# A change to a kernel

A Trainium2 kernel in Tile for eight cores. Each change is traced through the code before it is run; then its result is given, and at the end why.

## The inputs

From the reference program:

~~~python
D_MODEL = 1024
BATCH = 1
SEQ = 256
DEPTH = 1
RET_HEADS = 4
RET_DK = 128
RET_DV = 256
RET_QK = RET_HEADS * RET_DK
RET_V = RET_HEADS * RET_DV
RET_CHUNK = 128
MOBA_HEADS = 8
MOBA_DH = 128
MOBA_W = MOBA_HEADS * MOBA_DH
MOBA_BLOCK = 256
MOBA_TOPK = 3
MOBA_QCHUNK = 16
IN_WIDTHS = (RET_QK, RET_QK, RET_V, RET_V, MOBA_W, MOBA_W, MOBA_W, MOBA_W, D_MODEL, D_MODEL)
D_IN = sum(IN_WIDTHS)
NORM_EPS = 1e-6
kernel_name = "hybrid_retention_moba_gated"
_drawn_inputs = setup_float32
def setup_float32(seed: int = 0) -> dict:
    key = jax.random.key(0)
    ks = jax.random.split(key, 9)
    d = D_MODEL
    x = jax.random.normal(ks[0], (BATCH, SEQ, d), jnp.float32)
    ln_w = 1.0 + 0.02 * jax.random.normal(ks[1], (DEPTH, d), jnp.float32)
    w_in = jax.random.normal(ks[2], (DEPTH, d, D_IN), jnp.float32) * d ** -0.5
    ret_gn_w = 1.0 + 0.02 * jax.random.normal(ks[3], (DEPTH, RET_V), jnp.float32)
    w_ret_o = jax.random.normal(ks[4], (DEPTH, RET_V, d), jnp.float32) * RET_V ** -0.5
    w_moba_o = jax.random.normal(ks[5], (DEPTH, MOBA_W, d), jnp.float32) * MOBA_W ** -0.5
    w_out = jax.random.normal(ks[6], (DEPTH, d, d), jnp.float32) * d ** -0.5
    final_norm_w = 1.0 + 0.02 * jax.random.normal(ks[7], (d,), jnp.float32)
    return {"x": x, "ln_w": ln_w, "w_in": w_in, "ret_gn_w": ret_gn_w, "w_ret_o": w_ret_o,
            "w_moba_o": w_moba_o, "w_out": w_out, "final_norm_w": final_norm_w}
def setup_float32(seed=0):
    import zlib
    import numpy as np
    out = dict(_drawn_inputs(seed))
    spreads = {}
    factors = {'ln_w': 3.913, 'ret_gn_w': 8.0, 'final_norm_w': 2.867}
    for name, (base, spread) in spreads.items():
        noise = np.random.default_rng([zlib.crc32(name.encode()), seed]).standard_normal(out[name].shape)
        drawn = base * np.exp(spread * noise) if base else spread * noise
        out[name] = __import__('jax').numpy.asarray(drawn.astype(out[name].dtype))
    for name, factor in factors.items():
        out[name] = (out[name] * factor).astype(out[name].dtype)
    return out
def setup_inputs():
    return {k: jnp.asarray(v).astype(jnp.bfloat16) for k, v in setup_float32(0).items()}
~~~

## The kernel

This version passes the check below.

~~~python
import numpy as np
from concourse import mybir
import concourse.bass as bass
BF = mybir.dt.bfloat16
F32 = mybir.dt.float32
ACT = mybir.ActivationFunctionType
ALU = mybir.AluOpType
AX = mybir.AxisListType
ET = mybir.EngineType
GROUP = [list(range(8))]
EPS = 1e-6
CHUNKS = ((0, 0, 128), (1, 0, 64), (1, 64, 64))
DK_SCALE = 128.0 ** -0.5
NEG = -1e30
def input_shard_spec():
    eight = ("core_a", "core_b", "hbm")
    return {
        "w_ret_o": (None, None, eight),
        "w_moba_o": (None, None, eight),
        "w_out": (None, None, eight),
        "final_norm_w": (eight,),
    }
def _decays():
    par = np.zeros((8, 128, 4), np.float32)
    for core in range(4):
        for a in range(2):
            par[core, :, a] = 2.0 ** -(2 * core + a + 1)
        rate = -np.log1p(-(2.0 ** (-5.0 - core)))
        par[4 + core, :, 2] = rate
        par[4 + core, :, 3] = np.log(DK_SCALE) - 128.0 * rate
    return par
def kernel(tc, ins, outs):
    nc = tc.nc
    out = outs[0]
    x, w_in = ins["x"], ins["w_in"]
    par_d = nc.inline_tensor(_decays(), name="decays")
    with (
        tc.sbuf_pool(name="sb", bufs=1) as sb,
        tc.psum_pool(name="ps", bufs=6) as ps,
        tc.psum_pool(name="psg", bufs=2) as psg,
        tc.manual_schedule(engines={ET.PE, ET.Activation, ET.DVE, ET.SP}),
    ):
        def acc(shape=(128, 512), dt=F32, name="acc", pool=None):
            return (pool or ps).tile(list(shape), dt, name=name, tag="acc")
        def mm(o, l, r, start=True, stop=True):
            nc.tensor.matmul(o, l, r, start=start, stop=stop)
        xs = [sb.tile([128, 1024], BF, name=f"xs{t}") for t in range(2)]
        idn = sb.tile([128, 128], BF, name="idn")
        lnb = sb.tile([128, 8], BF, name="lnb")
        lnT = sb.tile([128, 8], F32, name="lnT")
        nc.sync.dma_start(out=xs[0][:], in_=x[0, 0:128, :])
        nc.sync.dma_start(out=lnb[:], in_=ins["ln_w"][0, :].rearrange("(p k) -> p k", k=8))
        nc.sync.dma_start(out=xs[1][:], in_=x[0, 128:256, :])
        nc.gpsimd.memset(idn[:], 1.0)
        nc.gpsimd.affine_select(
            out=idn[:], in_=idn[:], pattern=[[-1, 128]], compare_op=ALU.is_equal, fill=0.0, base=0, channel_multiplier=1
        )
        eps = sb.tile([128, 1], F32, name="eps")
        nc.vector.memset(eps[:], EPS)
        warm = sb.tile([128, 512], BF, name="warm")
        nc.vector.memset(warm[:], 0.0)
        ones = sb.tile([128, 128], BF, name="ones")
        nc.vector.memset(ones[:], 1.0)
        xq = [sb.tile([128, 128], BF, name=f"xq{t}") for t in range(2)]
        padt = sb.tile([128, 1], F32, name="padt")
        dummy = sb.tile([128, 1], F32, name="dummy")
        zall = [sb.tile([128, 9, 65], F32, name=f"zall{t}") for t in range(2)]
        for z_ in zall:
            nc.gpsimd.memset(z_[:, 8, 64:65], EPS)
        mhalf = sb.tile([128, 2], F32, name="mhalf")
        nc.gpsimd.memset(mhalf[:], -0.5)
        wA = sb.tile([128, 8, 256], BF, name="wA")
        act_id = nc.scalar.partition_id()
        act_col = (act_id % 4) * 256 + 1024 + ((7 - act_id) // 4) * 2048
        nc.scalar.dma_start(
            out=wA[:, 0:4, :], in_=w_in[0, :, bass.ds(act_col, 256)].rearrange("(p k) c -> p k c", k=8)[:, 0:4, :]
        )
        def rsqrt(o, i, add=None):
            if add is not None:
                nc.gpsimd.tensor_scalar(o, i, add, None, ALU.add)
                i = o
            nc.gpsimd.tensor_tensor(o, i, mhalf[:, 0 : o.shape[1]], ALU.pow)
        def table(func):
            nc.scalar.activation(dummy[:], eps[:], func)
        tabs = sb.tile([128, 512], F32, name="tabs")
        par = sb.tile([128, 4], F32, name="par")
        rel = sb.tile([128, 256], F32, name="rel")
        rel_m = sb.tile([128, 256], F32, name="rel_m")
        rel_r = sb.tile([128, 256], F32, name="rel_r")
        nc.gpsimd.iota(rel[:], pattern=[[-1, 256]], base=128, channel_multiplier=1, allow_small_or_imprecise_dtypes=True)
        for dst, step, fill, base in ((rel_m, -1, -NEG, 128), (rel_r, 1, NEG, 0)):
            nc.gpsimd.affine_select(
                out=dst[:],
                in_=rel[:],
                pattern=[[step, 256]],
                compare_op=ALU.is_ge,
                fill=fill,
                base=base,
                channel_multiplier=-step,
            )
        wB = sb.tile([128, 8, 256], BF, name="wB")
        wC = sb.tile([128, 8, 256], BF, name="wC")
        wD = sb.tile([128, 8, 256], BF, name="wD")
        wgr = sb.tile([128, 8, 128], BF, name="wgr")
        wgm = sb.tile([128, 8, 128], BF, name="wgm")
        wro = sb.tile([128, 4, 2, 128], BF, name="wro")
        wmo = sb.tile([128, 4, 2, 128], BF, name="wmo")
        wou = sb.tile([128, 8, 128], BF, name="wou")
        fnw = sb.tile([128, 128], BF, name="fnw")
        fnr = sb.tile([1, 128], BF, name="fnr")
        gnb = sb.tile([128, 2], BF, name="gnb")
        gnw = sb.tile([128, 2], F32, name="gnw")
        hT = sb.tile([128, 8, 256], BF, name="hT")
        ssq = sb.tile([128, 2], F32, name="ssq")
        msq = sb.tile([128, 2], F32, name="msq")
        hrst = sb.tile([128, 2], F32, name="hrst")
        rst = sb.tile([128, 2], F32, name="rst")
        junk = sb.tile([128, 1024], BF, name="junk")
        RB = sb.tile([128, 256], F32, name="RB")
        dg = sb.tile([128, 2, 2, 128], BF, name="dg")
        rhi = sb.tile([128, 2], BF, name="rhi")
        rlo = sb.tile([128, 2], F32, name="rlo")
        sg = sb.tile([128, 2, 256], F32, name="sg")
        mine = [sb.tile([128, t + 1, 2, 128 // (t + 1)], BF, name=f"mine{t}") for t in range(2)]
        every = [sb.tile([128, 8, 2, n], BF, name=f"every{i}") for i, (_, _, n) in enumerate(CHUNKS)]
        tg = sb.tile([128, 2, 256], F32, name="tg")
        ymine = [sb.tile([128, n], BF, name=f"ymine{i}") for i, (_, _, n) in enumerate(CHUNKS)]
        yall = [sb.tile([128, 8, 128], BF, name=f"yall{t}") for t in range(2)]
        zmine = [sb.tile([128, 65], F32, name=f"zmine{t}") for t in range(2)]
        def warmup(n, cols=512):
            pw = acc(name="pw")
            for i in range(n):
                mm(pw[:, 0:cols], warm[:, 0:128], warm[:, 0:cols])
        table(ACT.Tanh)
        warmup(5)
        for t in range(2):
            nc.scalar.activation(junk[:], xs[t][:], ACT.Square, scale=1.0 / 32, accum_out=ssq[:, t : t + 1])
        nc.vector.tensor_copy(lnT[:], lnb[:])
        for t, k0, k1 in ((0, 0, 4), (0, 4, 8), (1, 0, 4), (1, 4, 6), (1, 6, 8)):
            n = k1 - k0
            pt = acc((128, 512), BF, name="pt")
            xv = xs[t][:].rearrange("p (d k) -> p k d", k=8)
            for k in range(k0, k1):
                nc.tensor.transpose(pt[:, (k - k0) * 128 : (k - k0 + 1) * 128], xv[:, k, :], idn[:])
            if (t, k0) != (1, 6):
                nc.vector.tensor_tensor(
                    hT[:, k0:k1, t * 128 : (t + 1) * 128],
                    pt[:, 0 : n * 128].rearrange("p (k s) -> p k s", k=n),
                    lnT[:, k0:k1].unsqueeze(2).broadcast_to([128, n, 128]),
                    ALU.mult,
                )
            else:
                for k in range(k0, k1):
                    nc.scalar.activation(
                        hT[:, k, t * 128 : (t + 1) * 128],
                        pt[:, (k - k0) * 128 : (k - k0 + 1) * 128],
                        ACT.Copy,
                        scale=lnT[:, k : k + 1],
                    )
        nc.gpsimd.tensor_scalar(msq[:], ssq[:], EPS, None, ALU.add)
        rsqrt(rst[:], msq[:])
        nc.gpsimd.tensor_scalar(hrst[:], rst[:], 0.5, None, ALU.mult)
        nc.vector.tensor_copy(rhi[:], rst[:])
        nc.vector.tensor_tensor(rlo[:], rst[:], rhi[:], ALU.subtract)
        for i, r in enumerate((rst, rlo)):
            for t in range(2):
                nc.vector.tensor_scalar(dg[:, t, i, :], idn[:], r[:, t : t + 1], None, ALU.mult)
        def bcast_rstd():
            prb = acc((128, 256), name="prb", pool=psg)
            for t in range(2):
                for i in range(2):
                    mm(prb[:, t * 128 : (t + 1) * 128], ones[:], dg[:, t, i, :], start=(i == 0), stop=(i == 1))
            nc.scalar.activation(RB[:], prb[:], ACT.Copy)
        def wload(dst, col, n, k0=0, k1=8):
            src = w_in[0, :, bass.ds(col, n)].rearrange("(p k) c -> p k c", k=8)
            nc.sync.dma_start(out=dst[:, k0:k1, :], in_=src[:, k0:k1, :])
        def whalves(dst, col):
            wload(dst, col, 256, 0, 4)
            wload(dst, col, 256, 4, 8)
        sid = nc.sync.partition_id()
        p4 = sid % 4
        moba = (7 - sid) // 4
        b_col = p4 * 128 + moba * (p4 * 128 + 4096)
        c_col = p4 * 128 + 512 + moba * (p4 * 128 + 5632)
        d_col = p4 * 256 + 2048 + moba * 3072
        wload(wA, p4 * 256 + 1024 + moba * 2048, 256, 4, 8)
        whalves(wB, b_col)
        nc.sync.dma_start(out=par[:], in_=par_d[bass.ds(sid, 1), :, :].rearrange("a p c -> (a p) c"))
        whalves(wC, c_col)
        whalves(wD, d_col)
        nc.sync.dma_start(out=fnr[:], in_=ins["final_norm_w"][:].unsqueeze(0))
        nc.sync.dma_start(out=gnb[:], in_=ins["ret_gn_w"][0, bass.ds(p4 * 256, 256)].rearrange("(p c) -> p c", c=2))
        wload(wgr, sid * 128 + 7168, 128)
        wload(wgm, sid * 128 + 8192, 128)
        for dst, nm, pat in ((wro, "w_ret_o", "(h p c) n -> p h c n"), (wmo, "w_moba_o", "(h c p) n -> p h c n")):
            nc.sync.dma_start(out=dst[:], in_=ins[nm][0, :, :].rearrange(pat, p=128, c=2))
        def wou_load(k0, k1):
            src = ins["w_out"][0, :, :].rearrange("(k p) c -> p k c", p=128)
            nc.sync.dma_start(out=wou[:, k0:k1, :], in_=src[:, k0:k1, :])
        wou_load(0, 4)
        def projT(w, name, mid=None, pool=None):
            pp = acc((128, 256), name=name, pool=pool)
            mids = mid if isinstance(mid, dict) else {4: mid}
            for k in range(8):
                if mids.get(k) is not None:
                    mids[k]()
                mm(pp[:], w(k), hT[:, k, :], start=(k == 0), stop=(k == 7))
            return pp
        def cols(w, c0):
            return lambda k: w[:, k, c0 : c0 + 128]
        def projV(w, t, parts=1, mids={}):
            v = sb.tile([128, 256], BF, name=f"v{t}")
            n = 256 // parts
            for a in range(parts):
                pv = acc((128, n), name="pv")
                for k in range(8):
                    if (a, k) in mids:
                        mids[a, k]()
                    mm(
                        pv[:],
                        hT[:, k, t * 128 : (t + 1) * 128],
                        w[:, k, a * n : (a + 1) * n],
                        start=(k == 0),
                        stop=(k == 7),
                    )
                nc.scalar.activation(v[:, a * n : (a + 1) * n], pv[:], ACT.Copy, scale=rst[:, t : t + 1])
            return v
        def pad():
            nc.vector.memset(padt[0:1, 0:1], 0.0)
        def to_mine(t, c, src, other):
            def halves(a):
                return a.rearrange("p (h s) -> p h s", h=t + 1)
            nc.vector.tensor_tensor(mine[t][:, :, c, :], halves(src), halves(other), ALU.mult)
        def scaled(pp, name, dt=BF, s=None):
            o = sb.tile([128, 256], dt, name=name)
            if s is None:
                nc.vector.tensor_tensor(o[:], pp[:], RB[:], ALU.mult)
            else:
                nc.vector.scalar_tensor_tensor(o[:], pp[:], s, RB[:], ALU.mult, ALU.mult)
            return o
        def silu_a(pg, c):
            g = scaled(pg, f"g{c}", F32)
            th = sb.tile([128, 256], F32, name=f"th{c}")
            nc.scalar.activation(th[:], g[:], ACT.Tanh, scale=0.5)
            return g, th
        def silu_b(g, th, c):
            nc.vector.scalar_tensor_tensor(sg[:, c, :], th[:], 1.0, g[:], ALU.add, ALU.mult)
        def gate_proj(i, mid=None):
            return projT(cols((wgr, wgm)[i], 0), f"pgate{i}", mid, psg)
        def gate_act(pg, i):
            gs = scaled(pg, f"gs{i}", F32)
            if i == 0:
                nc.vector.memset(wou[0:1, 4, 0:1], 0.0)
            nc.scalar.activation(tg[:, i, :], gs[:], ACT.Tanh, scale=0.5)
        pid = nc.partition_id()
        for t in range(2):
            nc.gpsimd.tensor_scalar(xq[t][:], xs[t][:, bass.ds(pid * 128, 128)], 4.0, None, ALU.mult)
        with tc.If(pid < 4) as cmp:
            for a in range(2):
                nc.scalar.activation(tabs[:, a * 256 : (a + 1) * 256], rel_m[:], ACT.Copy, scale=par[:, a : a + 1])
            def scores(t):
                n = 128 * (t + 1)
                S = acc((128, 2, n), name="S")
                for a in range(2):
                    mm(S[:, a, :], qT[a][:, t * 128 : (t + 1) * 128], kT[a][:, 0:n])
                return S
            def softmax(S, t):
                n = 128 * (t + 1)
                nm = sb.tile([128, 2], F32, name=f"nm{t}")
                B = sb.tile([128, 2, n], F32, name=f"B{t}")
                for a in range(2):
                    nc.vector.tensor_tensor_reduce(
                        B[:, a, :],
                        S[:, a, :],
                        tabs[:, a * 256 + 256 - n : a * 256 + 256],
                        1.0,
                        -NEG,
                        ALU.add,
                        ALU.min,
                        nm[:, a : a + 1],
                    )
                P = sb.tile([128, 2, n], BF, name=f"P{t}")
                rs = sb.tile([128, 2], F32, name=f"rs{t}")
                for a in range(2):
                    nc.scalar.activation(
                        P[:, a, :], B[:, a, :], ACT.Exp, bias=nm[:, a : a + 1], scale=-1.0, accum_out=rs[:, a : a + 1]
                    )
                return P, rs
            def normdiag(rs, t):
                ri = sb.tile([128, 2], F32, name=f"ri{t}")
                nc.vector.reciprocal(ri[:], rs[:])
                di = sb.tile([128, 2, 128], BF, name=f"di{t}")
                for a in range(2):
                    nc.vector.tensor_scalar(di[:, a, :], idn[:], ri[:, a : a + 1], None, ALU.mult)
                return di
            def ptrans(P, di, t):
                PT = acc((128, 2, t + 1, 128), name="PT")
                for a in range(2):
                    for b in range(t + 1):
                        mm(PT[:, a, b, :], P[:, a, b * 128 : (b + 1) * 128], di[:, a, :])
                Ps = sb.tile([128, 2, t + 1, 128], BF, name=f"Ps{t}")
                nc.scalar.activation(Ps[:], PT[:], ACT.Copy)
                return Ps
            def pv_out(Ps, t, a):
                oT = acc((128, 128), name="oT")
                for b in range(t + 1):
                    mm(
                        oT[:],
                        v[b][:, a * 128 : (a + 1) * 128],
                        Ps[:, a, b, :],
                        start=(b == 0),
                        stop=(b == t),
                    )
                to_mine(t, a, oT[:], sg[:, a, t * 128 : (t + 1) * 128])
            pq0, pq1 = acc((128, 256), name="pq0"), acc((128, 256), name="pq1")
            for t in range(2):
                ts = slice(t * 128, (t + 1) * 128)
                for k0 in (0, 4):
                    for pq, c0 in ((pq0, 0), (pq1, 128)):
                        for k in range(k0, k0 + 4):
                            mm(pq[:, ts], wA[:, k, c0 : c0 + 128], hT[:, k, ts], start=(k == 0), stop=(k == 7))
            pk0 = projT(cols(wB, 0), "pk0", bcast_rstd)
            q0 = scaled(pq0, "mq0", s=-DK_SCALE)
            q1 = scaled(pq1, "mq1", s=-DK_SCALE)
            k0_ = scaled(pk0, "mk0")
            k1_ = scaled(projT(cols(wB, 128), "pk1"), "mk1")
            qT, kT = [q0, q1], [k0_, k1_]
            st = {}
            def all_scores():
                S0 = scores(0)
                st["p0"] = softmax(S0, 0)
                S1 = scores(1)
                st["p1"] = softmax(S1, 1)
            pg0 = projT(cols(wC, 0), "pg0", all_scores)
            (P0, rs0), (P1, rs1) = st["p0"], st["p1"]
            di0 = normdiag(rs0, 0)
            g0, th0 = silu_a(pg0, 0)
            pg1 = projT(cols(wC, 128), "pg1")
            Ps0 = ptrans(P0, di0, 0)
            g1, th1 = silu_a(pg1, 1)
            di1 = normdiag(rs1, 1)
            silu_b(g0, th0, 0)
            v = [projV(wD, 0, 2)]
            Ps1 = ptrans(P1, di1, 1)
            silu_b(g1, th1, 1)
            v.append(
                projV(wD, 1, 2, {(0, 2): lambda: pv_out(Ps0, 0, 0), (0, 7): lambda: pv_out(Ps0, 0, 1)})
            )
            pad()
            pgate = gate_proj(0, {1: lambda: pv_out(Ps1, 1, 0), 4: lambda: pv_out(Ps1, 1, 1)})
            gate_act(pgate, 0)
            gate_act(gate_proj(1), 1)
        with cmp.Else():
            v = [projV(wA, 0)]
            nc.scalar.activation(tabs[:, 0:256], rel_r[:], ACT.Exp, bias=par[:, 3:4], scale=par[:, 2:3])
            v.append(projV(wA, 1))
            pq = projT(cols(wB, 0), "pq", bcast_rstd)
            q = scaled(pq, "rq")
            kk = scaled(projT(cols(wC, 0), "pk"), "rk")
            A = []
            def inner():
                for b in range(2):
                    n = 256 - 128 * b
                    S = acc((128, 256), name="S")
                    mm(S[:, 0:n], kk[:, b * 128 : (b + 1) * 128], q[:, b * 128 : 256])
                    a_ = sb.tile([128, n], BF, name=f"A{b}")
                    nc.vector.tensor_tensor(a_[:], S[:, 0:n], tabs[:, 0:n], ALU.mult)
                    A.append(a_)
            def rawproj(w, t, mid, at=4):
                pv = acc((128, 256), name="pg")
                for k in range(8):
                    if k == at:
                        mid()
                    mm(pv[:], hT[:, k, t * 128 : (t + 1) * 128], w[:, k, :], start=(k == 0), stop=(k == 7))
                th = sb.tile([128, 256], F32, name=f"th{t}")
                nc.scalar.activation(th[:], pv[:], ACT.Tanh, scale=hrst[:, t : t + 1])
                return pv, th
            bs = sb.tile([128, 2, 6], F32, name="bs")
            mv = sb.tile([128, 2, 2], F32, name="mv")
            rsd = sb.tile([128, 2], F32, name="rsd")
            po = [acc((128, 256), name="po") for t in range(2)]
            def outputs():
                mm(po[0][:], A[0][:, 0:128], v[0][:])
                mm(po[1][:], A[0][:, 128:256], v[0][:], start=True, stop=False)
                mm(po[1][:], A[1][:], v[1][:], start=False, stop=True)
                for t in range(2):
                    nc.vector.bn_stats(bs[:, t, :], po[t][:])
                    nc.vector.bn_aggr(mv[:, t, :], bs[:, t, :])
                    nc.gpsimd.tensor_scalar(
                        rsd[:, t : t + 1], mv[:, t, 1:2], EPS, msq[:, t : t + 1], ALU.add, ALU.mult
                    )
                    rsqrt(rsd[:, t : t + 1], rsd[:, t : t + 1])
            u = [sb.tile([128, 256], F32, name=f"u{t}") for t in range(2)]
            on = [sb.tile([128, 256], BF, name=f"on{t}") for t in range(2)]
            dr = [sb.tile([128, 128], BF, name=f"dr{t}") for t in range(2)]
            def gated(t):
                pg, th = pgs[t]
                nc.vector.scalar_tensor_tensor(u[t][:], th[:], 1.0, pg[:], ALU.add, ALU.mult)
                nc.vector.scalar_tensor_tensor(on[t][:], po[t][:], mv[:, t, 0:1], u[t][:], ALU.subtract, ALU.mult)
            def flip(t):
                for c in range(2):
                    pT = acc((128, 128), name="pT")
                    mm(pT[:], on[t][:, c : c + 255 : 2], dr[t][:])
                    to_mine(t, c, pT[:], gnw[:, c : c + 1].broadcast_to([128, 128]))
            inner()
            pgs = [rawproj(wD, 0, outputs)]
            nc.gpsimd.tensor_copy(gnw[:], gnb[:])
            nc.scalar.activation(dr[0][:], idn[:], ACT.Copy, scale=rsd[:, 0:1])
            pgs.append(rawproj(wD, 1, lambda: None))
            nc.scalar.activation(dr[1][:], idn[:], ACT.Copy, scale=rsd[:, 1:2])
            gated(0)
            def first():
                nc.vector.scalar_tensor_tensor(u[1][:], pgs[1][1][:], 1.0, pgs[1][0][:], ALU.add, ALU.mult)
                pad()
                flip(0)
            pgate0 = gate_proj(0, {5: first})
            nc.vector.scalar_tensor_tensor(on[1][:], po[1][:], mv[:, 1, 0:1], u[1][:], ALU.subtract, ALU.mult)
            pgate1 = gate_proj(1, {5: lambda: flip(1)})
            warmup(7)
            gate_act(pgate0, 0)
            gate_act(pgate1, 1)
        wou_load(4, 8)
        with tc.collective(
            replica_groups=GROUP,
            shared_outs=[a[:] for a in every + yall] + [a[:, 0:8, :] for a in zall],
            sems=2 + 2 * len(CHUNKS),
        ) as cc:
            def allgather(i, dst, src, pat):
                inc = cc.remote_dma_broadcast_einops(dst, src, remote_sem=cc.sems[i], repeat=pat)
                cc.wait_inc(cc.sems[i], inc, acquire=[dst])
            for ci, (t, s0, n) in enumerate(CHUNKS):
                allgather(ci, every[ci][:], mine[t][:, s0 // n, :, :], "R p c s -> S p R c s")
            def combine(ci, t, s0, n, ys):
                nc.vector.tensor_tensor(ymine[ci][:], ys[0][:], ys[1][:], ALU.add)
                allgather(len(CHUNKS) + ci, yall[t][:, :, s0 : s0 + n], ymine[ci][:], "R p f -> S p R f")
            late = None
            for ci, (t, s0, n) in enumerate(CHUNKS):
                ys = []
                for i, w in enumerate((wro, wmo)):
                    pr = acc((128, n), name="pr")
                    for hh in range(4):
                        for c in range(2):
                            mm(
                                pr[:],
                                w[:, hh, c, :],
                                every[ci][:, (4 if i == 0 else 0) + hh, c, :],
                                start=(hh == 0 and c == 0),
                                stop=(hh == 3 and c == 1),
                            )
                    y = sb.tile([128, n], F32, name=f"y{ci}{i}")
                    nc.vector.scalar_tensor_tensor(
                        y[:], tg[:, i, t * 128 + s0 : t * 128 + s0 + n], 1.0, pr[:], ALU.add, ALU.mult
                    )
                    ys.append(y)
                    if late is not None:
                        combine(*late)
                        late = None
                late = (ci, t, s0, n, ys)
                if ci != 1:
                    combine(*late)
                    late = None
            table(ACT.Sqrt)
            pf = acc((128, 128), name="pf", pool=psg)
            mm(pf[:], ones[0:1, :], fnr[:])
            nc.scalar.activation(fnw[:], pf[:], ACT.Copy)
            for t in range(2):
                pz = acc((128, 128), name="pz")
                mm(pz[:], idn[:], xq[t][:], start=True, stop=False)
                for i in range(8):
                    mm(pz[:], yall[t][:, i, :], wou[:, i, :], start=False, stop=(i == 7))
                nc.vector.scalar_tensor_tensor(
                    zmine[t][:, 0:64].bitcast(BF), pz[:], 0.25, fnw[:], ALU.mult, ALU.mult
                )
                zj = sb.tile([128, 128], BF, name=f"zj{t}")
                nc.scalar.activation(zj[:], pz[:], ACT.Square, scale=1.0 / 128, accum_out=zmine[t][:, 64:65])
                allgather(2 * len(CHUNKS) + t, zall[t][:, 0:8, :], zmine[t][:], "R p f -> S p R f")
        fs = [sb.tile([128, 1], F32, name=f"fs{t}") for t in range(2)]
        fq = [sb.tile([128, 1], F32, name=f"fq{t}") for t in range(2)]
        fo = [sb.tile([128, 8, 128], BF, name=f"fo{t}") for t in range(2)]
        def total(t):
            nc.vector.tensor_reduce(fs[t][:], zall[t][:, :, 64], AX.X, ALU.add)
            nc.scalar.activation(fq[t][:], fs[t][:], ACT.Sqrt)
        def part(eng, t, q0, q1):
            o, i = fo[t][:, q0:q1, :], zall[t][:, q0:q1, 0:64].bitcast(BF)
            if eng is nc.vector:
                eng.tensor_scalar(o, i, fs[t][:], None, ALU.mult)
            else:
                eng.activation(o, i, ACT.Copy, scale=fs[t][:])
        total(0)
        for t in range(2):
            nc.vector.reciprocal(fs[t][:], fq[t][:])
            part(nc.vector, t, 0, 4)
            part(nc.scalar, t, 6, 8)
            if t == 0:
                total(1)
            part(nc.vector, t, 4, 6)
            for q in (0, 4):
                nc.sync.dma_start(
                    out=out[0, t * 128 : (t + 1) * 128, q * 128 : q * 128 + 512],
                    in_=fo[t][:, q : q + 4, :].rearrange("p q c -> p (q c)"),
                )
~~~

## The check

Each version is built for the chip and then run in the instruction-level simulator with its race detector on. The run must end, and the outputs must be finite and agree with the reference within bounds. A version can fail by a data race, a semaphore race, a deadlock, NaN or inf, wrong values, a read of memory that it has not written, or a refusal by the build. The simulator fills memory that was never written with NaN and refuses most reads of bytes that still belong to an earlier tile. Tile gives a tile its slot at its first write; tiles of one tag take their slots in the order in which the code first writes them, while other ready work may be reordered; a deadlock over slots is found when the kernel is built. The race detector takes semaphore waits and drains, with what follows from them, as order. Queue order serves between TensorE's matmuls and transposes, except in the row-tile case below; on another engine it does not order a compute instruction's write after an earlier compute instruction's read, whatever the distance. It also counts as data races, when nothing orders them, two engines on one PSUM bank and 32-partition quadrant, reads included; two matmuls from different row tiles of one tiling mode into one bank and quadrant; and two Pool instructions in which different Q7 cores both read or both write the same 16 partitions, the cores being counted from each operand's start partition. A wait on an engine's compute instruction covers its earlier compute instructions. Most reads of SBUF or PSUM bytes last written under another tensor's name are refused, padding included.

## Change 1, to the kernel above

~~~diff
--- before.py
+++ after.py
@@ -467,12 +467,19 @@
                 pz = acc((128, 128), name="pz")
                 mm(pz[:], idn[:], xq[t][:], start=True, stop=False)
                 for i in range(8):
-                    mm(pz[:], yall[t][:, i, :], wou[:, i, :], start=False, stop=(i == 7))
-                nc.vector.scalar_tensor_tensor(
+                    last = nc.tensor.matmul(pz[:], yall[t][:, i, :], wou[:, i, :], start=False, stop=(i == 7))
+                payload = nc.vector.scalar_tensor_tensor(
                     zmine[t][:, 0:64].bitcast(BF), pz[:], 0.25, fnw[:], ALU.mult, ALU.mult
                 )
                 zj = sb.tile([128, 128], BF, name=f"zj{t}")
-                nc.scalar.activation(zj[:], pz[:], ACT.Square, scale=1.0 / 128, accum_out=zmine[t][:, 64:65])
+                square = nc.scalar.activation(zj[:], pz[:], ACT.Square, scale=1.0 / 128, accum_out=zmine[t][:, 64:65])
+                tc.declare_no_dep(square.ins, payload.ins, reason="both only read pz")
+                tc.add_manual_dep(
+                    square.ins,
+                    last.ins.name,
+                    mybir.DependencyInfo(mybir.DependencyClass.Sync, mybir.DependencyReason.DATA),
+                    reason="square reads pz",
+                )
                 allgather(2 * len(CHUNKS) + t, zall[t][:, 0:8, :], zmine[t][:], "R p f -> S p R f")
         fs = [sb.tile([128, 1], F32, name=f"fs{t}") for t in range(2)]
         fq = [sb.tile([128, 1], F32, name=f"fq{t}") for t in range(2)]
~~~

### Trace

1. The diff has one hunk, inside `for t in range(2)` of the collective block.
 - `last = nc.tensor.matmul(...)` replaces `mm(...)`: same operands, same start and stop. It touches `pz` (tag "acc", pool `ps`), `yall[t]` and `wou`.
 - `payload = nc.vector.scalar_tensor_tensor(...)` only names the existing instruction, which reads `pz` and `fnw` and writes `zmine[t][:, 0:64]`.
 - `square = nc.scalar.activation(...)` only names the existing instruction, which reads `pz` and writes `zj` and `zmine[t][:, 64:65]`.
 - `tc.declare_no_dep(square.ins, payload.ins, ...)` takes away the edge from the square to the payload.
 - `tc.add_manual_dep(square.ins, last.ins.name, ... Sync ...)` adds an edge from the square to the last matmul.
 - No shape, tag, semaphore or buffer size changes.

2. Matmul call. `mm(o, l, r, start, stop)` calls `nc.tensor.matmul(o, l, r, start=start, stop=stop)`. The new line gives `pz[:], yall[t][:, i, :], wou[:, i, :], start=False, stop=(i == 7)`.
 - The group opens with `mm(pz[:], idn[:], xq[t][:], start=True, stop=False)`. Trip i=0 adds, i=4 adds, i=7 adds with stop set, and `last` then holds trip i=7.
 - For t=1 the name is rebound before it is used. The accumulation is unchanged, so this part is closed.

3. Could the square read `pz` before the sum is complete? With the payload edge gone, the square might have lost an order it inherited through the payload.
 - The manual edge names `last.ins.name`, of class Sync, so the square waits for matmul i=7 to complete.
 - The Trainium skill's tensor engine page says that matmuls start and complete in program order. The identity matmul and trips 0 to 6 are therefore covered too.
 - The edge points from the later instruction to the earlier one in both rounds, so it makes no cycle. The read after write on `pz` is closed by the new edge.

4. Do the two writes to `zmine[t]` collide? The tile is `[128, 65]` F32.
 - The payload writes columns 0 to 63, bytes 0 to 255 of each partition: 128 bf16 values through the bitcast.
 - The accumulator output goes to column 64, bytes 256 to 259.
 - The byte ranges are disjoint, so their order does not matter for the data. The all-gather source `zmine[t][:]` reads both ranges. Each writer stays recorded as a writer of its own range, and the removed pair edge is not one of the gather's edges. No unwritten byte is read.

5. Do the two reads of `pz` need an order? `pz = acc((128, 128), name="pz")` is 512 bytes per partition, padded to one 2 KiB bank, on partitions 0 to 127: one bank, all four quadrants.
 - The payload is a VectorE read of `pz[:]`, and the square is a ScalarE read of `pz[:]`. Both span the same bank and all four quadrants.
 - The reason string "both only read pz" is true for values, but the Trainium skill's PSUM page warns that two engines on one bank and quadrant raise `PSUM_COLLISION`, with ScalarE reading against VectorE reading included. The stated check also counts reads of two engines on one bank and quadrant as a data race.
 - The pair therefore needs an order, and the edge that supplied it is the one now declared away.

6. Does something else order them? Round t=0 first.
 - The payload's needs are the last matmul and `fnw`, written by `nc.scalar.activation(fnw[:], pf[:], ACT.Copy)`. That copy precedes the square on ScalarE, so a wait on it covers ScalarE only up to the copy, not the square.
 - The square's needs are the last matmul, `eps`-free immediates, `zj0` (a fresh tile under its own name) and `zmine0` column 64, which has no earlier accessor. None of these waits on VectorE at or after the payload.
 - `table(ACT.Sqrt)` and the `fnw` copy both lie before the square, and neither waits on the payload.
 - In the other direction, the payload writes `zmine0[:, 0:64]`, which the square does not touch. No path runs from square to payload.
 - Both instructions become ready on the same completion, that of matmul i=7, and so are likely to overlap in time as well as being unordered.

7. Round t=1.
 - `pz` is another slot of the six in `ps`. The payload now finds `fnw` already written and waits on its last matmul; the square waits on the same matmul.
 - The payload of t=1 follows the payload of t=0 on VectorE, and the square of t=1 follows the square of t=0 on ScalarE. Those are same-engine relations and give no cross-engine order inside the pair.
 - The all-gather of t=0 joins both t=0 instructions, but neither t=1 instruction reads its result: `zall[0]` is first read by `total(0)`, after the block. Round 1 is unordered too.

8. Might the ScalarE read fall in another quadrant or bank? Both instructions use the full `pz[:]`, start partition 0, 128 partitions, the same 128 columns. There is no split by partition, so the overlap is total.

9. Remaining places.
 - Release of the `pz` slot depends on all accessors, and both readers stay recorded as accessors, so no reuse fault follows.
 - `fs` and `fo` read `zall` only after the gathers. Operand legality is unchanged: `pz` is the only PSUM tensor input of the payload, and `fnw` is in SBUF.
 - The definition of `declare_no_dep` is not printed. Its name and arguments say that the pair edge is dropped, and the manual edge beside it makes sense only then.

10. Weighing. The values and the gather would be right, and nothing points to a deadlock or an unwritten read. The one fault is the unordered pair of VectorE and ScalarE reads of one PSUM bank in all quadrants, met at t=0 on every core and again at t=1. No remaining wait closes it, so the race detector is expected to report a PSUM bank conflict first. The residual doubt is whether the builder keeps a bank order despite the declaration.

Verdict before the run: it fails with a data race (chance of passing: 8 in 100).

### Result

The version failed with a data race.

~~~text
concourse.bass_interp.WorkerRaceCondition: Worker process crashed during simulation: 2 (exit code 1), 7 (exit code 1)
Worker 2 raised bass_rust.PsumBankConflict: PSUM bank conflict (core 1): DVE READ(pz_723) and the earlier Activation READ(pz_723) both use PSUM bank 4, partitions 0-31, and nothing orders them: the earlier instruction is Activation instruction #26 and engine DVE is only synchronized with Activation instructions through #25. Two engines may not access one 2048-byte PSUM bank within the same 32-partition quadrant at the same time, reads included and whether or not their bytes overlap (here partitions 0-127 on Activation and 0-127 on DVE): the bank is one single-ported RAM per partition and the h [cut]
Prior Instruction I-735 : ACT Activation wait:S[PE_88]>=211 out=[dt.bfloat16@zj0_734_set:[[128, 128], [1, 128]], dt.float32@zmine0_181_set+64:[[65, 128], [1, 1]]] in=[dt.float32@pz_723_set:[[128, 128], [1, 128]], 0, 0.0078125, 0] func=ActivationFunctionType.Square  update:S[Activation_88]++1 layer=timed_kernel
Current Instruction I-733 : DVE TensorScalarPtr wait:S[Activation_88]>=24 out=[dt.bfloat16@zmine0_181_set:[[130, 128], [1, 128]]] in=[dt.float32@pz_723_set:[[128, 128], [1, 128]], 0.25, dt.bfloat16@fnw_155_set:[[128, 128], [1, 128]]] op0=AluOpType.mult reverse0=False op1=AluOpType.mult reverse1=False apply_transpose=False is_tensor_scalar_addr=False is_scalar_tensor_tensor=True is_tensor_tensor_scan=False negate_second_output=False  update:S[DVE_88]++1 layer=timed_kernel
Prior Instruction Traceback:
File "kernel.py", line 475, in kernel
square = nc.scalar.activation(zj[:], pz[:], ACT.Square, scale=1.0 / 128, accu
~~~

## Trying a fix

Steps 5 and 6 found it: on core 1, I-733 (payload, DVE) and I-735 (square, Activation #26, writing `zj0`) read `pz_723` in bank 4; DVE is synchronized only through #25. `tc.declare_no_dep` removed their order. Issuing the square first restores one without delaying it behind the payload.

~~~diff
--- before.py
+++ after.py
@@ -469,10 +469,6 @@
                 for i in range(8):
                     last = nc.tensor.matmul(pz[:], yall[t][:, i, :], wou[:, i, :], start=False, stop=(i == 7))
-                payload = nc.vector.scalar_tensor_tensor(
-                    zmine[t][:, 0:64].bitcast(BF), pz[:], 0.25, fnw[:], ALU.mult, ALU.mult
-                )
                 zj = sb.tile([128, 128], BF, name=f"zj{t}")
                 square = nc.scalar.activation(zj[:], pz[:], ACT.Square, scale=1.0 / 128, accum_out=zmine[t][:, 64:65])
-                tc.declare_no_dep(square.ins, payload.ins, reason="both only read pz")
                 tc.add_manual_dep(
                     square.ins,
@@ -480,4 +476,7 @@
                     mybir.DependencyInfo(mybir.DependencyClass.Sync, mybir.DependencyReason.DATA),
                     reason="square reads pz",
+                )
+                nc.vector.scalar_tensor_tensor(
+                    zmine[t][:, 0:64].bitcast(BF), pz[:], 0.25, fnw[:], ALU.mult, ALU.mult
                 )
                 allgather(2 * len(CHUNKS) + t, zall[t][:, 0:8, :], zmine[t][:], "R p f -> S p R f")
~~~

The square waits for matmul 7 of its round, and the payload, now later in the code, gets the tracked bank edge to the square in both rounds. The gather still has both writers of `zmine[t]` before it. No tile, tag, count or value changes. ScalarE waits on nothing from the payload, so no cycle arises. The small risk is a bank edge that behaves differently with the readers reversed. Chance of passing: 93 in 100.

The patched version passed the check.

The run confirms the new order, for the races the detector knows; the patched version was not run on a chip. The patch cures the fault: Tile again orders the two `pz` reads, in both rounds. It keeps the aim that the square does not wait for the payload. It gives up any overlap of the two, and the payload now waits for the square. The manual edge was not tested alone. No other place needs mending.

## Why change 1 failed

The deciding rule is in the check's text and the Trainium skill's PSUM page: two engines may not access one bank and 32-partition quadrant at once, reads included. Before the change, Tile's own dependency for two engines on one bank made the square wait for the payload.

A run on a chip would be harmed if the reads overlap: the PSUM page reports `PSUM_COLLISION` and mostly wrong data for colliding readers. Not run there.

The trace in hindsight. The forecast of change 1 was right. Step 5 decided it, with step 6 finding no path between the two. Step 10's doubt, "whether the builder keeps a bank order despite the declaration", is settled: for this pair it does not. Step 9 rested on the unprinted `declare_no_dep`, and the result bears its reading out. The message shows the t=0 round; step 7's t=1 pair was never reported on its own, and the patched version orders it as well.

To carry over. When a change declares away a dependency between a VectorE and a ScalarE instruction because both only read a PSUM tile, check that another wait still orders them, since reads of one bank and quadrant by two engines conflict.
